# A change to a kernel

A Trainium2 kernel in raw Bass. Each change is traced through the code before it is run; then its result is given, and at the end why.

## The inputs

From the reference program:

~~~python
D_MODEL = 2048
BATCH = 1
SEQ = 256
DEPTH = 1
DEC_BATCH = 8
DEC_SEQ = 16
PAST_LEN = 128
CHUNK = 64
Q_BLOCK = 128
SPARSE_Q_BLOCK = CHUNK
MLA_HEADS = D_MODEL // 256
MLA_NOPE = 128
MLA_ROPE = 64
MLA_V = 128
KV_LORA = 512
DSA_HEADS = D_MODEL // 256
DSA_HEAD_DIM = 128
IDX_HEADS = 16
IDX_DIM = 64
TOPK_MAX = 256
N_BUCKETS = 32
MAX_DISTANCE = 128
ROPE_THETA = 10000.0
EPS = 1e-6
WIDTH_A = MLA_HEADS * MLA_V
WIDTH_B = DSA_HEADS * DSA_HEAD_DIM
MIX_WIDTH = WIDTH_A + WIDTH_B
IN_SPLITS = (MLA_HEADS * (MLA_NOPE + MLA_ROPE), KV_LORA, MLA_ROPE, WIDTH_A,
             WIDTH_B, WIDTH_B, WIDTH_B, IDX_HEADS * IDX_DIM, IDX_DIM, IDX_HEADS, WIDTH_B)
IN_WIDTH = sum(IN_SPLITS)
kernel_name = "hybrid_mla_dsa_streaming_step"
_drawn_inputs = setup_inputs
def setup_inputs(seed: int = 0) -> dict:
    key = jax.random.key(seed)
    ks = jax.random.split(key, 24)
    nrm = lambda k, shape, s=1.0: jax.random.normal(k, shape, jnp.float32) * s
    return {
        "x_prompt": nrm(ks[0], (BATCH, SEQ, D_MODEL)),
        "x_sample": nrm(ks[1], (DEC_BATCH, DEC_SEQ, D_MODEL)),
        "cache_mla_ckv": nrm(ks[2], (DEPTH, DEC_BATCH, PAST_LEN, KV_LORA)),
        "cache_mla_krope": nrm(ks[3], (DEPTH, DEC_BATCH, PAST_LEN, MLA_ROPE)),
        "cache_dsa_k": nrm(ks[4], (DEPTH, DEC_BATCH, PAST_LEN, DSA_HEADS, DSA_HEAD_DIM)),
        "cache_dsa_v": nrm(ks[5], (DEPTH, DEC_BATCH, PAST_LEN, DSA_HEADS, DSA_HEAD_DIM)),
        "cache_idx_k": nrm(ks[6], (DEPTH, DEC_BATCH, PAST_LEN, IDX_DIM)),
        "c_prompt": nrm(ks[7], (BATCH, D_MODEL)),
        "c_sample": nrm(ks[8], (DEC_BATCH, D_MODEL)),
        "w_ada": nrm(ks[9], (DEPTH, D_MODEL, 3 * D_MODEL), 0.5 * D_MODEL ** -0.5),
        "b_ada": nrm(ks[10], (DEPTH, 3 * D_MODEL), 0.02),
        "ln_gain": 1.0 + nrm(ks[11], (DEPTH, D_MODEL), 0.02),
        "w_in": nrm(ks[12], (DEPTH, D_MODEL, IN_WIDTH), D_MODEL ** -0.5),
        "mla_kv_gain": 1.0 + nrm(ks[13], (DEPTH, KV_LORA), 0.02),
        "w_uk": nrm(ks[14], (DEPTH, MLA_HEADS, MLA_NOPE, KV_LORA), KV_LORA ** -0.5),
        "w_uv": nrm(ks[15], (DEPTH, MLA_HEADS, MLA_V, KV_LORA), KV_LORA ** -0.5),
        "rel_bias": nrm(ks[16], (N_BUCKETS, DSA_HEADS), 0.5),
        "out_gain_a": 1.0 + nrm(ks[17], (DEPTH, WIDTH_A), 0.02),
        "out_gain_b": 1.0 + nrm(ks[18], (DEPTH, WIDTH_B), 0.02),
        "w_out": nrm(ks[19], (DEPTH, MIX_WIDTH, D_MODEL), MIX_WIDTH ** -0.5),
        "final_gain": 1.0 + nrm(ks[20], (D_MODEL,), 0.02),
    }
def setup_inputs(seed=0):
    import zlib
    import numpy as np
    out = dict(_drawn_inputs(seed))
    spreads = {}
    factors = {'mla_kv_gain': 7.98,
     'out_gain_a': 156.158,
     'out_gain_b': 162.162,
     'final_gain': 23.331,
     'cache_mla_ckv': 8.0,
     'cache_mla_krope': 8.0}
    for name, (base, spread) in spreads.items():
        noise = np.random.default_rng([zlib.crc32(name.encode()), seed]).standard_normal(out[name].shape)
        drawn = base * np.exp(spread * noise) if base else spread * noise
        out[name] = __import__('jax').numpy.asarray(drawn.astype(out[name].dtype))
    for name, factor in factors.items():
        out[name] = (out[name] * factor).astype(out[name].dtype)
    return out
~~~

## The kernel

This version passes the check below. Parts that the changes do not touch are left out, as marked.

~~~python
from contextlib import ExitStack
import numpy as np
import concourse.bass as bass
from concourse import mybir
F32 = mybir.dt.float32
F32R = mybir.dt.float32r
ALU = mybir.AluOpType
ACT = mybir.ActivationFunctionType
AX = mybir.AxisListType
P = 128
D = 2048
KT = D // P
NT = 3
TOK = NT * P
SEQ, DB, DS, PAST = 256, 8, 16, 128
HEADS, HD, ROPE, LORA = 8, 128, 64, 512
# ... lines 17 to 21 left out
TOPK_P, TOPK_S = min(256, SEQ // 4), min(256, NKEY // 4)
PAD_S = -TOPK_S % 8
# ... lines 24 to 26 left out
MLA_SCALE = float(HD + ROPE) ** -0.5
# ... lines 28 to 49 left out
CHUNKS = chunks()
# ... lines 51 to 79 left out
UNITS = units()
# ... lines 81 to 85 left out
LAST_UNIT = {ch[:2]: UNITS.index((c, KT // ch[2] - 1)) for c, ch in enumerate(CHUNKS)}
def banks():
    out, before, ring = [], [], 0
# ... lines 89 to 103 left out
        before.append([sum(x.count(b) for x in out) for b in mine])
# ... lines 105 to 107 left out
STEP_BANKS = {
    "gains": "S", "bias": "O", "xT": "T", "uvT": "S", "modT": "S", "ckT": "T", "kiT": "S", "qrT": "T", "qrsT": "TO",
    "ukT": "T", "kn": "O", "vm": "O", "mp": "S", "mt": "T", "mv": "O", "ql": "O", "krc": "T",
    "st": "T", "ss": "S", "sp": "S", "so": "O", "oa": "O", "ysq": "O",
    "kic": "T", "ip": "S", "is": "T", "iacc": "O", "kl": "TO", "dp": "S", "dt": "T", "dv": "O",
    "ks": "TO", "ds": "S", "dsp": "S", "dso": "O", "dsoT": "T", "dsn": "O",
# ... lines 114 to 116 left out
def plan():
    rows = [[] for _ in UNITS]
    def put(u, *steps):
        rows[u] += steps
# ... lines 121 to 129 left out
    for g in range(1, 4):
        for t in range(NT):
            put(LAST_UNIT["ada", g - 1] + (3, 5, 11)[t], ("xT", NT * g + t))
    for q in range(4):
        u = LAST_UNIT["ada", q] + 1
# ... lines 135 to 139 left out
    u = LAST_UNIT["ada", 3]
# ... lines 141 to 146 left out
    u = LAST_UNIT["ckv", 0] + 1
    put(u, ("ckn", 0))
    run(u + 1, "ckT", NT)
    u = LAST_UNIT["m1", 0] + 1
# ... lines 151 to 156 left out
    for h in range(HEADS + 1):
        if h < HEADS:
            put(max(u + h - 4, LAST_UNIT["m1", 0] + 5), ("ld_uk", h))
# ... lines 160 to 163 left out
    u = max(u + HEADS + 5, LAST_UNIT["qn", 3] + 1)
# ... lines 165 to 190 left out
    assert u < LAST_UNIT["qi", 0]
    run(u, "osq", 8)
    put(u + 8, ("ysq", 0))
    run(u + 6, "kic", 2)
    u = max(u + 9, LAST_UNIT["ga", 3] + 2)
# ... lines 196 to 199 left out
    u = LAST_UNIT["qi", 3] + 1
# ... lines 201 to 214 left out
    u = max(u + len(ROUNDS), LAST_UNIT["qb", 3] + 1)
# ... lines 216 to 218 left out
    for n in range(DB + 3):
        for kind, lag in (("dsoT", 3), ("dsp", 1), ("dso", 2), ("ds", 0), ("ks", -1)):
# ... lines 221 to 227 left out
            put(u + n, ("ld_vc", n))
    u += DB
    put(u, ("ld_v", 0))
    run(u + 3, "dsn", 2)
    for h in range(HEADS + 2):
        for kind, lag in (("dp", 0), ("dt", 1), ("dv", 2)):
            if 0 <= h - lag < HEADS:
                put(u + h, (kind, h - lag))
# ... lines 236 to 245 stand in the diff
    assert v < w0 + 4
    for i in range(8):
        put(GB3_UNITS[i // 4] + 1 + i % 4 // 2, ("yh", i))
    for i in range(8):
        put(w0 + 1 + i // 2, ("yh", 8 + i))
    put(w0, ("ld_gate", 0))
    put(w0, ("ld_fgain", 0))
    return rows
# ... lines 254 to 270 left out
def rel_bucket(rel):
    n = np.abs(rel)
    large = np.full(n.shape, 8)
# ... lines 274 to 304 left out
def program(nc, i, o, ctx):
# ... lines 306 to 312 left out
    hT_hi = fixed("hT_hi", [P, KT, TOK], F32R)
    hT_lo = fixed("hT_lo", [P, KT, TOK], F32R)
# ... lines 315 to 318 left out
    cs = fixed("cs", [P, KT, 32])
# ... lines 320 to 323 left out
    ones = fixed("ones", [P, P])
# ... lines 325 to 328 left out
    modT = fixed("modT", [P, 2, KT, 9])
    gcol = fixed("gcol", [P, 64])
# ... lines 331 to 336 left out
    def at(name, kib, shape, dt=F32):
        off = u0 + int(kib * 1024)
        assert off + 4 * int(np.prod(shape[1:])) <= 229344, name
        return nc.alloc_sbuf_tensor_at(name, shape, dt, offset=off)
    wuvT = at("wuvT", 0, [P, CB, HEADS * HD])
    x_sb = at("x_sb", 16, [P, NT, D])
    xsT = at("xsT", 40, [P, KT, TOK])
# ... lines 344 to 360 left out
    qnT = at("qnT", 16, [P, HEADS, TOK])
    qrT = at("qrT", 28, [P, 4, SEQ])
    qrsT = at("qrsT", 33, [P, DB, HEADS, DS])
    ckvT = at("ckvT", 37, [P, CB, TOK])
    krT = [at("krT0", 43, [P, TOK]), at("krT1", 94, [P, TOK])]
    kiT = at("kiT", 44.5, [P, TOK])
    knT = at("knT", 46, [P, HEADS, SEQ])
    vm = at("vm", 54, [P, 2, HEADS * HD])
    wuk = at("wuk", 62, [P, 2, LORA])
    wukT = at("wukT", 66, [P, 2, CB, HD])
# ... lines 371 to 373 left out
    o_aT = at("o_aT", 82, [P, HEADS, TOK])
# ... lines 375 to 383 left out
    q_iT = at("q_iT", 16, [P, HEADS, SEQ])
    q_isT = at("q_isT", 24, [P, DB, HEADS, DS])
    idx = at("idx", 33, [P, NT, SEQ])
    work = at("work", 36, [P, NT, SEQ])
    nsel = at("nsel", 39, [P, NT, SEQ])
    mx8 = at("mx8", 42, [P, 8])
    rl = at("rl", 58, [P, 512])
    rls = at("rls", 60, [P, 2, NKEY])
    osq = at("osq", 62, [P, 2, TOK])
# ... lines 393 to 398 stand in the diff
    hankel = at("hankel", 62, [P, HEADS, SEQ])
    vp = at("vp", 28, [P, 2, HEADS * HD])
    o_bT = at("o_bT", 16, [P, HEADS, TOK])
    kcT = at("kcT", 28, [P, HEADS, NKEY])
    vc = at("vc", 42, [P, HEADS * HD])
    vs = at("vs", 12, [P, HEADS * HD])
    dsoS = at("dsoS", 94, [P, 2 * P])
    znew = at("znew", 33, [P, DB, P])
    pnew = [at("pnew0", 37, [P, HEADS // 2, P]),
# ... lines 408 to 414 left out
    ps = [nc.alloc_psum_tensor(f"proj{n}", [P, 512], F32) for n in range(NPB)]
    bank = {n: nc.alloc_psum_tensor(f"bank{n}", [P, 512], F32) for n in "STO"}
# ... lines 417 to 420 left out
    g_d = nc.dram_tensor("gate_scratch", [16, P, TOK], F32).ap()
    sems = {}
    def sem(name):
        if name not in sems:
            sems[name] = ctx.enter_context(nc.semaphore(name))
        return sems[name]
# ... lines 427 to 429 left out
    full = {b: sem(f"bank_{b}_full") for b in "STO"}
# ... lines 431 to 439 left out
    def unit_sources(kind, j, k0, k1):
# ... lines 441 to 453 left out
        c0, w = {"ckv": (CKV0, 512), "kb": (KB0, 512), "vb": (VB0, 512), "ga": (GA0, 256), "qi": (QI0, 256),
                 "gb": (GB0, 256), "qb": (QB0, 256)}[kind]
# ... lines 456 to 469 left out
    def last_unit(u):
        c, k = UNITS[u]
        return k == KT // CHUNKS[c][2] - 1
    def filled(eng, kind, n, b=None):
        b = b or STEP_BANKS[kind][-1]
        eng.wait_ge(full[b], USES[kind, n, b] + 1)
    def emptied(eng, kind, n, b=None):
        b = b or STEP_BANKS[kind][-1]
        eng.wait_ge(free[b], USES[kind, n, b] + 1)
    def moved(eng, kind, j):
        c = CHUNK_OF[kind, j]
        for b, before in zip(BANKS[c], BEFORE[c]):
            eng.wait_ge(proj_free[b], before + 1)
    staged = [ch[:2] for ch in CHUNKS if ch[0] in ("kb", "ga", "vb", "gb")]
# ... lines 484 to 490 left out
    def _(sp):
        sp.dma_start(c_rows[:, 0, :], i["c_sample"].rearrange("j (k p) -> (j k) p", p=P)).then_inc(sem("c_in"), 16)
        sp.dma_start(c_rows[0:KT, 1, :], i["c_prompt"].rearrange("j (k p) -> (j k) p", p=P)).then_inc(sem("c_in"), 16)
        sp.dma_start(eye[:], i["c_eye"]).then_inc(sem("eye_in"), 16)
        for u, (c, k) in enumerate(UNITS):
# ... lines 496 to 500 left out
            if kind in ("m0", "m1"):
                h0 = 4 * (kind == "m1")
                for n in range(per):
                    src = w_in[:, per * k + n, QA0 + 192 * h0:QA0 + 192 * (h0 + 4)]
                    sp.dma_start(dst[:, n, 0:256].rearrange("p (h e) -> p h e", e=ROPE),
                                 src.rearrange("p (h e) -> p h e", e=192)[:, :, P:192]).then_inc(raw_loaded[slot], 16)
            for at0, w, src in unit_sources(kind, j, per * k, per * (k + 1)):
                sp.dma_start(dst[:, :, at0:at0 + w], src).then_inc(raw_loaded[slot], 16)
# ... lines 509 to 515 left out
    def _(pool):
        pool.memset(ones[:], 1.0).then_inc(sem("ones_set"), 1)
        def load(dst, src, name):
            pool.dma_start(dst, src).then_inc(sem(name), 16)
# ... lines 520 to 540 left out
        def bias(_):
            emptied(pool, "bias", 0)
# ... lines 543 to 598 left out
        def ld_g(n):
# ... lines 600 to 605 left out
            stored(pool, "ga" if n < 8 else "gb", n // 2 % 4)
# ... lines 607 to 626 left out
        def ld_vc(b):
            if b == 0:
                stored(pool, "vb", 1)
                pool.wait_ge(sem("nsel_ready"), NT)
                filled(pool, "is", DB - 1)
                load(vs[:], out_rows["vb"][1], "vs_in")
            else:
                filled(pool, "dso", b - 1)
            load(vc[:], i["cache_dsa_v"][0, b].rearrange("s h d -> s (h d)"), "vc_in")
        def ld_res(_):
            filled(pool, "dv", HEADS - 1)
            load(res[:, 0:2, :], x_rows[0], "res_in")
            load(res[:, 2, :], x_rows[1], "res_in")
        def ld_gate(_):
            filled(pool, "dv", HEADS - 1)
            filled(pool, "dsn", 1)
            pool.wait_ge(gate_out, 16 * 8)
            load(gateB[:, 0, :], bass.AP(gate_d.tensor, 0, [[0, P], [1, D]]), "gateB_in")
            for b in range(DB):
                load(gateB[DS * b:DS * (b + 1), 1, :], bass.AP(gate_d.tensor, D * (b + 1), [[0, DS], [1, D]]), "gateB_in")
        def ld_fgain(_):
            stored(pool, "gb", 3)
# ... lines 649 to 652 left out
        for u, (c, k) in enumerate(UNITS):
            kind, j = CHUNKS[c][:2]
            if last_unit(u) and (kind, j) in staged_count:
# ... lines 656 to 660 left out
                else:
                    n = 2 * j + (8 if kind == "gb" else 0)
                    pool.dma_start(g_d[n:n + 2].rearrange("n p t -> p n t"),
                                   stage[:, 0:2, 0:TOK]).then_inc(staged_out, 16)
# ... lines 665 to 672 left out
        stored(pool, "gb", 3)
# ... lines 674 to 677 left out
    def _(act):
        chain = sem("act_chain")
        links = [0]
        def link(ins):
            links[0] += 1
            ins.then_inc(chain, 1)
            act.wait_ge(chain, links[0])
        def copy(out, in_, scale=1.0, func=ACT.Copy, **kw):
            return nc.scalar.activation(out, in_, func, scale=scale, **kw)
# ... lines 687 to 697 left out
        def evict(c, u):
# ... lines 699 to 708 left out
            for n, b in enumerate(BANKS[c]):
                src = ps[b]
                if kind == "ada":
                    if j >= 2:
                        filled(act, "modT", j - 2)
                    ins = copy(modA[:, j % 2, :], src[:, 0:256])
                elif kind == "ckv":
                    ins = copy(ckvn[:, n, :], src[:])
                elif kind in ("m0", "m1"):
                    h0, c0, w = (0, 0, 64) if kind == "m0" else (4, 64, 80)
                    copy(qrr[:, n, h0:h0 + 4, :].rearrange("p h e -> p (h e)"), src[:, 0:256])
                    ins = copy(misc[:, n, c0:c0 + w], src[:, 256:256 + w])
                elif kind == "qn":
                    ins = copy(qnT[:, 2 * j + n, :], src[:, 0:TOK], scale=MLA_SCALE)
                elif kind == "qb":
                    ins = copy(q_bT[:, 2 * j + n, :], src[:, 0:TOK], scale=DSA_SCALE)
                elif kind == "qi":
                    copy(q_iT[:, 2 * j + n, :], src[:, 0:SEQ])
                    ins = copy(q_isT[:, :, 2 * j + n, :], src[:, SEQ:TOK].rearrange("p (b t) -> p b t", t=DS))
                else:
                    w = 512 if nb == NT else TOK
                    ins = copy(stage[:, n, 0:w], src[:, 0:w])
                ins.then_inc(proj_free[b], 1)
        def gains(n):
            filled(act, "gains", n, "S")
            copy(gcol[:], bank["S"][:, 0:64]).then_inc(free["S"], 1)
# ... lines 735 to 737 left out
        def xsq(t):
# ... lines 739 to 741 left out
            nc.scalar.activation(sqx[:, 0, :], x_sb[:, t, 0:D // 2], ACT.Square,
                                 accum_out=stat[:, 2 * t:2 * t + 1]).then_inc(sem("xsq"), 1)
        def xr(_):
            act.wait_ge(sem("xms"), 1)
            nc.scalar.activation(stat[:, 12:15], stat[:, 8:11], ACT.Sqrt).then_inc(sem("xrms"), 1)
# ... lines 747 to 751 left out
        def h(kt):
            act.wait_ge(sem("mod_ready"), kt // MQ + 1)
            link(nc.scalar.activation(xsT[:, kt, 0:SEQ], xsT[:, kt, 0:SEQ], ACT.Identity, scale=modT[:, 1, kt, 0:1],
# ... lines 755 to 757 left out
        def ckn(_):
            moved(act, "ckv", 0)
            for t in range(NT):
                if t:
                    act.wait_ge(sem("csq"), t)
                nc.scalar.activation(sqj[:], ckvn[:, t, :], ACT.Square,
                                     accum_out=stat[:, 16 + t:17 + t]).then_inc(sem("csq"), 1)
            act.wait_ge(sem("cms"), 1)
            nc.scalar.activation(stat[:, 24:27], stat[:, 20:23], ACT.Sqrt).then_inc(sem("crms"), 1)
# ... lines 767 to 778 left out
        def qrT_(t):
            filled(act, "qrT", t, "T")
            copy(qrT[:, :, P * t:P * (t + 1)], bank["T"][:].rearrange("p (k q) -> p k q", q=P),
                 scale=MLA_SCALE).then_inc(free["T"], 1)
        def qrsT_(n):
            for g, b in enumerate("TO"):
                filled(act, "qrsT", n, b)
                for hh in range(4):
                    ins = copy(qrsT[0:ROPE, :, 4 * g + hh, :],
                               bank[b][0:ROPE, P * hh:P * (hh + 1)].rearrange("p (b t) -> p b t", t=DS),
                               scale=MLA_SCALE)
# ... lines 790 to 793 left out
        def expo(e, parts, src=None):
            for p0, w, s0 in parts:
                ins = nc.scalar.activation(probs[:, e, p0:p0 + w], probs[:, e, p0:p0 + w] if src is None else src,
# ... lines 797 to 836 left out
                ins = copy(pnew[n][:, :, DS * b:DS * (b + 1)],
                           bank["S"][:, 2 * P + 64 * n:2 * P + 64 * (n + 1)].rearrange("p (h t) -> p h t", t=DS))
            ins.then_inc(free["S"], 1)
        def dso(b):
            filled(act, "dso", b, "O")
            if b:
                filled(act, "dsoT", b - 1)
            copy(dsoS[:], bank["O"][:, 0:2 * P]).then_inc(free["O"], 1)
        def osq_(n):
# ... lines 846 to 860 stand in the diff
            nc.scalar.activation(gl[:, n % GL, :], gl[:, n % GL, :], ACT.Silu).then_inc(sem("gl_silu"), 1)
        def yh(n):
            if n % 4 == 0:
                act.wait_ge(unit_used, GB3_UNITS[n // 4] + 1)
            act.wait_ge(sem("y_done"), n + 1)
            src = o_aT if n < 8 else o_bT
            copy(hT_hi[:, n, :], src[:, n % 8, :]).then_inc(sem("hT_hi_ready"), 1)
        def kic_(n):
# ... lines 869 to 891 left out
        steps = {"gains": gains, "bias": bias, "xsq": xsq, "xr": xr, "xT": xT, "h": h, "ckn": ckn, "ckT": ckT,
                 "kiT": kiT_,
                 "qrT": qrT_, "qrsT": qrsT_, "vm": vm_, "mp": mp, "mt": mt, "krc": krc_, "st": st, "ss": ss, "sp": sp,
                 "osq": osq_, "ysq": ysq, "y": y, "yh": yh, "kic": kic_, "ip": ip, "is": is_, "kl": kl, "dp": dp,
                 "dt": dt,
                 "ks": ks, "ds": ds, "dsp": dsp, "dso": dso}
        def y_lo(t):
            act.wait_ge(sem("frstd"), t + 1)
            copy(res[:, t, 0:D // 2], res[:, t, 0:D // 2], scale=stat[:, 48 + t:49 + t]).then_inc(sem("y_lo"), 1)
# ... lines 901 to 904 left out
        copy(cs[:, :, 1:9].rearrange("p k j -> p j k"), bank["S"][:, 0:P].rearrange("p (j k) -> p j k", k=KT),
             func=ACT.Silu)
        copy(cs[:, :, 0], bank["S"][:, P:P + KT], func=ACT.Silu).then_inc(sem("cs_ready"), 1)
        for u in range(LEAD):
            split(u)
        for u, (c, k) in enumerate(UNITS):
# ... lines 911 to 917 left out
            if last_unit(u) and CHUNKS[c][0] == "wo":
                j = CHUNKS[c][1]
                for t in range(NT):
# ... lines 921 to 924 left out
                    nc.scalar.activation(sqf[:], res[:, t, 512 * j:512 * (j + 1)], ACT.Square,
                                         accum_out=ssq_y[:, t, j:j + 1]).then_inc(sem("fsq"), 1)
                    if j == 2 and t == NT - 1:
                        copy(stat[:, 63:64], stat[:, 62:63], func=ACT.Sqrt)
                    if j == 3:
                        act.wait_ge(sem("fms"), 1)
                        act.wait_ge(sem("fsq"), n + 1)
                        nc.scalar.activation(stat[:, 56 + t:57 + t], ssq_y[:, t, 3:4], ACT.Sqrt, scale=1.0 / D,
# ... lines 933 to 937 left out
    def _(dve):
        chain = sem("dve_chain")
        links = [0]
        def link(ins):
            links[0] += 1
            ins.then_inc(chain, 1)
            dve.wait_ge(chain, links[0])
        V = nc.vector
# ... lines 946 to 955 left out
        def xsq(t):
            dve.wait_ge(sem("x_in"), 32)
            half = x_sb[:, t, D // 2:D]
            link(V.tensor_tensor_reduce(sqx[:, 1, :], half, half, 1.0, 0.0, ALU.mult, ALU.add,
                                        stat[:, 2 * t + 1:2 * t + 2]))
        def xr(_):
            dve.wait_ge(sem("xsq"), NT)
            sums = stat[:, 0:6].rearrange("p (t g) -> p t g", g=2)
            link(V.tensor_reduce(stat[:, 8:11], sums, AX.X, ALU.add))
            V.tensor_scalar(stat[:, 8:11], stat[:, 8:11], 1.0 / D, EPS, ALU.mult, ALU.add).then_inc(sem("xms"), 1)
            dve.wait_ge(sem("xrms"), 1)
            link(V.reciprocal(stat[:, 12:15], stat[:, 12:15]))
# ... lines 968 to 970 left out
        def uvT(h_):
            filled(dve, "uvT", h_, "S")
            V.tensor_copy(wuvT[:, :, HD * h_:HD * (h_ + 1)],
                          bank["S"][:].rearrange("p (k v) -> p k v", v=HD)).then_inc(free["S"], 1)
        def modT_(n):
            filled(dve, "modT", n)
            part = modT[:, :, MQ * n:MQ * (n + 1), :]
            emptied(dve, "gains", 0)
            b_cols = gcol[:, 32:64].rearrange("p (a k) -> p a k", a=2)[:, :, MQ * n:MQ * (n + 1)]
            for a in range(2):
                ins = V.tensor_tensor(part[:, a], bank["S"][:, P * a:P * (a + 1)].rearrange("p (k j) -> p k j", j=32)[:, :, 0:9],
                                      b_cols[:, a].unsqueeze(2).broadcast_to([P, MQ, 9]), ALU.add)
            ins.then_inc(free["S"], 1)
            emptied(dve, "modT", n)
# ... lines 985 to 987 left out
        def h(kt):
            dve.wait_ge(sem("mod_ready"), kt // MQ + 1)
            emptied(dve, "xT", NT * (kt // MQ) + NT - 1)
            smp = xsT[:, kt, SEQ:TOK].rearrange("p (b t) -> p b t", t=DS)
            link(V.tensor_tensor(smp, smp, modT[:, 1, kt, 1:9].unsqueeze(2).broadcast_to([P, DB, DS]), ALU.mult))
            V.tensor_tensor(smp, smp, modT[:, 0, kt, 1:9].unsqueeze(2).broadcast_to([P, DB, DS]),
                            ALU.add).then_inc(sem("h_ready"), 1)
# ... lines 995 to 998 left out
        def ckn(_):
            dve.wait_ge(sem("csq"), NT)
            V.tensor_scalar(stat[:, 20:23], stat[:, 16:19], 1.0 / LORA, EPS, ALU.mult, ALU.add).then_inc(sem("cms"), 1)
            dve.wait_ge(sem("crms"), 1)
            link(V.reciprocal(stat[:, 24:27], stat[:, 24:27]))
# ... lines 1004 to 1007 left out
        def rotate(out, src, cos, sin, w):
            t = [rt[:, n, 0:w] for n in range(4)]
            if len(src.shape) == 4:
                t = [a.rearrange("p (t h e) -> p t h e", t=src.shape[1], e=32) for a in t]
# ... lines 1012 to 1014 left out
            V.tensor_tensor(t[0], src[..., 0:32], cos, ALU.mult)
            V.tensor_tensor(t[1], src[..., 32:64], sin, ALU.mult)
            V.tensor_tensor(t[2], src[..., 32:64], cos, ALU.mult)
            link(V.tensor_tensor(t[3], src[..., 0:32], sin, ALU.mult))
            V.tensor_tensor(out[..., 0:32], t[0], t[1], ALU.subtract)
            return V.tensor_tensor(out[..., 32:64], t[2], t[3], ALU.add)
        def rk(_):
# ... lines 1022 to 1028 left out
            link(rotate(krd[:, :, 0, :], misc[:, :, 0:ROPE], cossin[:, 0], cossin[:, 1], NT * 32))
# ... lines 1030 to 1037 left out
        def ukT(h_):
            filled(dve, "ukT", h_, "T")
            V.tensor_copy(wukT[:, h_ % 2], bank["T"][:].rearrange("p (k n) -> p k n", n=HD)).then_inc(free["T"], 1)
        def kn(h_):
            filled(dve, "kn", h_, "O")
            V.tensor_copy(knT[:, h_, :], bank["O"][:, 0:SEQ]).then_inc(free["O"], 1)
        def prompt_max(kind, h_, mask):
            filled(dve, kind, h_, "S")
            e = h_ % 2
            for p0, w, s0 in ((0, P, 0), (P, 2 * P, 1)):
                ins = V.tensor_tensor_reduce(probs[:, e, p0:p0 + w], bank["S"][:, p0:p0 + w], mask(p0, w), 1.0,
                                             -BIG, ALU.add, ALU.max, stat[:, 40 + 2 * e + s0:41 + 2 * e + s0])
# ... lines 1050 to 1054 left out
            link(V.reciprocal(stat[:, 44 + 2 * e:46 + 2 * e], stat[:, 36 + 2 * e:38 + 2 * e]))
# ... lines 1056 to 1066 left out
            V.tensor_copy(o_aT[:, h_, 0:SEQ], bank["O"][:, 0:SEQ]).then_inc(free["O"], 1)
        def dv(h_):
            filled(dve, "dv", h_, "O")
            V.tensor_copy(o_bT[:, h_, 0:SEQ], bank["O"][:, 0:SEQ]).then_inc(free["O"], 1)
# ... lines 1071 to 1074 left out
        def krc_(n):
            if n == 0:
                V.memset(krcT[ROPE:P].rearrange("p b s -> p (b s)"), 0.0)
                V.memset(probsT[:, :, P:2 * P], 0.0)
                V.tensor_copy(krcT[0:ROPE, :, P:NKEY],
                              krT[0][0:ROPE, SEQ:TOK].rearrange("p (b t) -> p b t", t=DS)).then_inc(sem("krc_new"), 1)
# ... lines 1081 to 1087 left out
        def sample_max(kind, b):
            filled(dve, kind, b, "S")
            e = b % 2
            V.tensor_reduce(stat[:, 32 + 2 * e:33 + 2 * e], bank["S"][:, 0:NKEY], AX.X, ALU.max,
                            negate=True).then_inc(sem(kind + "_max"), 1)
            dve.wait_ge(free["S"], USES[kind, b, "S"] + 1)
            link(V.reciprocal(stat[:, 44 + 2 * e:45 + 2 * e], stat[:, 36 + 2 * e:37 + 2 * e]))
            scale = stat[:, 44 + 2 * e:45 + 2 * e]
            if kind == "ss":
                V.tensor_scalar(probs[:, e, 0:NKEY], probs[:, e, 0:NKEY], scale, None,
                                ALU.mult).then_inc(sem("ss_probs"), 1)
            else:
                V.tensor_scalar(probs[:, e, 0:P], probs[:, e, 0:P], scale, None, ALU.mult)
                V.tensor_scalar(znew[:, b, DS * b:DS * (b + 1)], probs[:, e, P:NKEY], scale, None,
# ... lines 1102 to 1105 left out
            sample_max("ds", b)
        def so(b):
            filled(dve, "so", b, "O")
            V.tensor_copy(qlT[:, :, b, :], bank["O"][:].rearrange("p (k q) -> p k q", k=CB)).then_inc(free["O"], 1)
        def oa(n):
            filled(dve, "oa", n, "O")
            V.tensor_copy(o_aT[:, 4 * n:4 * n + 4, SEQ:TOK],
                          bank["O"][:].rearrange("p (h q) -> p h q", q=P)).then_inc(free["O"], 1)
# ... lines 1114 to 1129 stand in the diff
        def yh(n):
            src = o_aT if n < 8 else o_bT
            dve.wait_ge(sem("hT_hi_ready"), KT + n + 1)
            V.tensor_tensor(hT_lo[:, n, :], src[:, n % 8, :], hT_hi[:, n, :].bitcast(F32),
                            ALU.subtract).then_inc(sem("hT_ready"), 1)
        def wsel_(_):
            dve.wait_ge(sem("wsel_zero"), 1)
            dve.wait_ge(sem("wcol_in"), 16 * HEADS)
# ... lines 1138 to 1142 left out
        def kic_(n):
            if n == 0:
                V.tensor_copy(kicT[:, :, P:NKEY],
                              kiT[:, SEQ:TOK].rearrange("p (b t) -> p b t", t=DS)).then_inc(sem("kic_new"), 1)
        def ip(n):
            if n == 0:
                V.tensor_copy(idx[:, 0, 0:P], negmask[:, 0:P])
                link(V.tensor_copy(idx[:, 1, :], negmask[:, P:3 * P]))
            dve.wait_ge(free["S"], USES["ip", n, "S"] + 1)
            t, per, w = (1, 2, SEQ) if n < 8 else (0, 4, P)
            for q, g in enumerate(index_heads(n)):
                ins = V.scalar_tensor_tensor(out=idx[:, t, 0:w], in0=rl[:, w * q:w * (q + 1)],
                                             scalar=wis[:, t, g:g + 1], in1=idx[:, t, 0:w],
                                             op0=ALU.mult, op1=ALU.add)
                if q < per - 1:
                    link(ins)
            ins.then_inc(sem("ip_sum"), 1)
            dve.wait_ge(sem("ip_sum"), n + 1)
        def iacc(b):
            if b == DB - 1:
                filled(dve, "iacc", b, "O")
                link(V.memset(idx[:, 2, NKEY:NKEY + PAD_S], BIG))
                V.tensor_copy(idx[:, 2, 0:NKEY], bank["O"][:, 0:NKEY]).then_inc(free["O"], 1)
                emptied(dve, "iacc", b)
        def tk(n):
            t, r0, nr = ROUNDS[n]
            w = {0: P, 1: SEQ, 2: NKEY + PAD_S}[t]
            total = (TOPK_P if t < 2 else TOPK_S + PAD_S) // 8
            for r in range(r0, r0 + nr):
                src, dst = (idx, work) if r % 2 == 0 else (work, idx)
                link(V.max(mx8[:], src[:, t, 0:w]))
                link(V.match_replace(dst[:, t, 0:w], mx8[:], src[:, t, 0:w], TAKEN))
            if r0 + nr == total:
# ... lines 1176 to 1181 left out
        def ks(b):
            if b == 0:
                emptied(dve, "iacc", DB - 1)
# ... lines 1185 to 1187 left out
                link(V.memset(qbd[:], 0.0))
# ... lines 1189 to 1194 left out
            V.tensor_copy(kcT[:, 4:8, 0:P], bank["O"][:].rearrange("p (h s) -> p h s", s=P)).then_inc(free["O"], 1)
# ... lines 1196 to 1202 left out
        def dsn(n):
            emptied(dve, "dsoT", DB - 1)
            filled(dve, "dsn", n)
            out = o_bT[:, 4 * n:4 * n + 4, SEQ:TOK]
            V.tensor_tensor(out, out, bank["O"][:].rearrange("p (h q) -> p h q", q=P), ALU.add).then_inc(free["O"], 1)
        steps = {"h": h, "hl": hl, "dsn": dsn, "xsq": xsq, "xr": xr, "uvT": uvT, "modT": modT_, "ckn": ckn, "rk": rk, "rq": rq,
                 "ukT": ukT,
                 "kn": kn, "mp": mp, "dp": dp, "mv": mv, "dv": dv, "ql": ql, "krc": krc_, "st": st, "ss": ss, "ds": ds,
                 "so": so, "oa": oa, "osq": osq_, "ysq": ysq, "y": y, "yh": yh, "wsel": wsel_, "kic": kic_, "ip": ip,
                 "iacc": iacc,
                 "tk": tk, "kl": kl, "ks": ks, "dsoT": dsoT}
        link(V.memset(stat[:], 0.0))
        V.memset(stat[:, 62:63], EPS).then_inc(sem("stat_set"), 1)
        V.memset(cs[:], 0.0).then_inc(sem("cs_zero"), 1)
        def last_norm(t):
            dve.wait_ge(sem("frms"), t + 1)
            rstd = stat[:, 48 + t:49 + t]
            V.reciprocal(rstd, stat[:, 56 + t:57 + t]).then_inc(sem("frstd"), 1)
# ... lines 1221 to 1227 left out
        for u, (c, k) in enumerate(UNITS):
# ... lines 1229 to 1231 left out
            if last_unit(u) and kind == "gate":
                dve.wait_ge(unit_used, u + 1)
                dve.wait_ge(sem("gate_b_in"), 64)
                V.tensor_tensor(modA[:, j, :], ps[4][:, 0:256], modA[:, j, :], ALU.add).then_inc(proj_free[4], 1)
# ... lines 1236 to 1240 left out
            if kind == "wo":
                cols = slice(512 * j, 512 * (j + 1))
                if j == 0:
                    dve.wait_ge(sem("res_in"), 32)
                    dve.wait_ge(sem("fgain_in"), 16)
                    dve.wait_ge(sem("gateB_in"), 16 * (DB + 1))
                for t, b in enumerate(BANKS[c]):
# ... lines 1248 to 1254 left out
                    V.tensor_tensor(res[:, t, cols], res[:, t, cols], gtmp[:, t, :],
                                    ALU.add).then_inc(sem("res_ready"), 1)
# ... lines 1257 to 1264 left out
                if j == 2:
                    link(V.tensor_reduce(stat[:, 52:55], ssq_y[:, :, 0:3], AX.X, ALU.add))
                    V.tensor_scalar(stat[:, 52:55], stat[:, 52:55], 1.0 / D, EPS, ALU.mult,
                                    ALU.add).then_inc(sem("fms"), 1)
        last_norm(NT - 1)
    @block.tensor
    def _(pe):
        mm, tr = nc.tensor.matmul, nc.tensor.transpose
        def take(kind, n, b):
            if USES[kind, n, b]:
                pe.wait_ge(free[b], USES[kind, n, b])
            return bank[b]
        def products(u):
# ... lines 1278 to 1289 left out
            if (kind, j) in (("kb", 0), ("ga", 0)) or kind == "wo":
                pe.wait_ge(sem("hT_ready"), per * (k + 1) + (KT if kind == "wo" else 0))
# ... lines 1292 to 1322 left out
        def gains(n):
            pe.wait_ge(sem("small_in"), 96)
            tr(take("gains", n, "S")[:, 0:64], gains_in[0:64, :], eye[0:64, 0:64]).then_inc(full["S"], 1)
        def bias(n):
            mm(take("bias", n, "O")[0:HEADS, :], relb[0:32, :], onehot[0:32, :], start=True,
               stop=True).then_inc(full["O"], 1)
        def xT(n):
# ... lines 1330 to 1335 left out
            ins.then_inc(full["T"], 1)
        def uvT(h_):
# ... lines 1338 to 1341 left out
            ins.then_inc(full["S"], 1)
        def modT_(n):
# ... lines 1344 to 1347 left out
            ins.then_inc(full["S"], 1)
        def ckT(t):
# ... lines 1350 to 1353 left out
            ins.then_inc(full["T"], 1)
        def kiT_(t):
            pe.wait_ge(sem("rk_ready"), 1)
            out = take("kiT", t, "S")
            tr(out[:, 0:P], krd[:, t].rearrange("p a e -> p (a e)"), eye[:])
            tr(out[:, P:2 * P], kid[:, t].rearrange("p a e -> p (a e)"), eye[:]).then_inc(full["S"], 1)
        def qrT_(t):
            pe.wait_ge(sem("rq_ready"), t + 1)
            out = take("qrT", t, "T")
            for q in range(4):
                ins = tr(out[:, P * q:P * (q + 1)], qro[:, t, 2 * q:2 * q + 2, :].rearrange("p h e -> p (h e)"), eye[:])
            ins.then_inc(full["T"], 1)
        def qrsT_(n):
            pe.wait_ge(sem("rq_ready"), NT)
            for g, b in enumerate("TO"):
                out = take("qrsT", n, b)
                for hh in range(4):
                    ins = tr(out[0:ROPE, P * hh:P * (hh + 1)], qro[:, 2, 4 * g + hh, :], eye[:])
                ins.then_inc(full[b], 1)
        def ukT(h_):
            pe.wait_ge(sem(f"wuk_in{h_ % 2}"), 16 * (h_ // 2 + 1))
            out = take("ukT", h_, "T")
            for q in range(CB):
                ins = tr(out[:, P * q:P * (q + 1)], wuk[:, h_ % 2, P * q:P * (q + 1)], eye[:])
            ins.then_inc(full["T"], 1)
        def kn(h_):
# ... lines 1380 to 1382 left out
            out = take("kn", h_, "O")
            for q in range(CB):
                ins = mm(out[:, 0:SEQ], wukT[:, h_ % 2, q, :], ckvT[:, q, 0:SEQ], start=q == 0, stop=q == CB - 1)
            ins.then_inc(full["O"], 1)
        def vm_(n):
            out = take("vm", n, "O")
# ... lines 1389 to 1391 left out
            for q in range(CB):
                ins = mm(out[:], ckvT[:, q, P * t:P * (t + 1)], wuvT[:, q, 512 * g:512 * (g + 1)], start=q == 0,
                         stop=q == CB - 1)
            ins.then_inc(full["O"], 1)
        def prompt_T(kind, scores, h_):
            pe.wait_ge(sem(scores + "_probs"), h_ + 1)
            out = take(kind, h_, "T")
            for q in range(3):
                ins = tr(out[:, P * q:P * (q + 1)], probs[:, h_ % 2, P * q:P * (q + 1)], eye[:])
            ins.then_inc(full["T"], 1)
        def prompt_values(kind, probs_kind, h_, v):
            pe.wait_ge(free["T"], USES[probs_kind, h_, "T"] + 1)
            out = take(kind, h_, "O")
            cols = slice(HD * h_, HD * (h_ + 1))
            mm(out[:, 0:SEQ], v[:, 0, cols], probsT[:, h_ % 2, 0:SEQ], start=True, stop=False)
            mm(out[:, P:SEQ], v[:, 1, cols], probsT[:, h_ % 2, SEQ:3 * P], start=False,
               stop=True).then_inc(full["O"], 1)
        def mp(h_):
# ... lines 1410 to 1413 left out
            out = take("mp", h_, "S")
            for t, c0, w in ((0, 0, P), (1, P, 2 * P)):
                rows = slice(P * t, P * (t + 1))
                mm(out[:, c0:c0 + w], qnT[:, h_, rows], knT[:, h_, 0:w], start=True, stop=False)
                ins = mm(out[:, c0:c0 + w], qrT[:, h_ // 2, rows], krT[h_ % 2][:, 0:w], start=False, stop=True)
            ins.then_inc(full["S"], 1)
# ... lines 1420 to 1423 left out
        def ql(h_):
            n = HEADS + h_
            pe.wait_ge(sem(f"wuk_in{n % 2}"), 16 * (n // 2 + 1))
            out = take("ql", h_, "O")
            for q in range(CB):
                ins = mm(out[:, P * q:P * (q + 1)], wuk[:, n % 2, P * q:P * (q + 1)], qnT[:, h_, SEQ:TOK], start=True,
                         stop=True)
            ins.then_inc(full["O"], 1)
        def krc_(n):
            pe.wait_ge(sem("krc_in"), 16)
            out = take("krc", n, "T")
            for q in range(4):
                ins = tr(out[0:ROPE, P * q:P * (q + 1)], krc[:, 4 * n + q, :], eye[:])
            ins.then_inc(full["T"], 1)
        def st(b):
            pe.wait_ge(sem(f"ckvc_in{b % 4}"), 16 * (b // 4 + 1))
            out = take("st", b, "T")
            for q in range(CB):
                ins = tr(out[:, P * q:P * (q + 1)], ckvc[:, b % 4, P * q:P * (q + 1)], eye[:])
            ins.then_inc(full["T"], 1)
        def ss(b):
# ... lines 1445 to 1449 left out
            out = take("ss", b, "S")
            for q in range(CB):
                mm(out[:, 0:NKEY], qlT[:, q, b, :], ckvcT[:, b % 2, q, :], start=q == 0, stop=False)
            mm(out[:, 0:NKEY], qrsT[:, b].rearrange("p h t -> p (h t)"), krcT[:, b, :], start=False,
               stop=True).then_inc(full["S"], 1)
        def sp(b):
            pe.wait_ge(sem("ss_probs"), b + 1)
            out = take("sp", b, "S")
            tr(out[:, P:2 * P], probs[:, b % 2, 0:P], eye[:])
            tr(out[0:DS, 2 * P:3 * P], probs[:, b % 2, P:NKEY], eye[:]).then_inc(full["S"], 1)
        def so(b):
            pe.wait_ge(free["S"], USES["sp", b, "S"] + 1)
            pe.wait_ge(sem(f"cnew_in{b % 2}"), 16 * (b // 2 + 1))
            out = take("so", b, "O")
            for q in range(CB):
                cols = slice(P * q, P * (q + 1))
                mm(out[:, cols], ckvc[:, b % 4, cols], probsT[:, b % 2, 0:P], start=True, stop=False)
                ins = mm(out[:, cols], cnew[:, b % 2, cols], probsT[:, b % 2, P:2 * P], start=False, stop=True)
            ins.then_inc(full["O"], 1)
        def oa(n):
            out = take("oa", n, "O")
            for q4 in range(4):
                h_ = 4 * n + q4
                for q in range(CB):
                    ins = mm(out[:, P * q4:P * (q4 + 1)], wuvT[:, q, HD * h_:HD * (h_ + 1)],
                             qlT[:, q, :, DS * h_:DS * (h_ + 1)], start=q == 0, stop=q == CB - 1)
# ... lines 1476 to 1482 stand in the diff
            for q in range(4):
                ins = tr(out[:, P * q:P * (q + 1)], kic[:, 4 * n + q].rearrange("p a e -> p (a e)"), eye[:])
            ins.then_inc(full["T"], 1)
        def ip(n):
            out = take("ip", n, "S")
            if n == 0:
                for j in range(4):
                    moved(pe, "qi", j)
            t, per, w = (1, 2, SEQ) if n < 8 else (0, 4, P)
            for q, g in enumerate(index_heads(n)):
                r = slice(IE * (g % 2), IE * (g % 2 + 1))
                ins = mm(out[:, w * q:w * (q + 1)], q_iT[r, g // 2, P * t:P * (t + 1)], kiT[r, 0:w], start=True,
                         stop=True)
            ins.then_inc(full["S"], 1)
        def is_(b):
            out = take("is", b, "T")
# ... lines 1499 to 1501 left out
            for a in range(2):
# ... lines 1503 to 1506 left out
                ins = mm(out[:, NKEY * a:NKEY * (a + 1)], q_isT[r, b].rearrange("p h t -> p (h t)"), kicT[r, b, :],
                         start=True, stop=True)
            ins.then_inc(full["T"], 1)
        def iacc(b):
            if b == 0:
                take("iacc", b, "O")
                pe.wait_ge(sem("wsel_ready"), 1)
            pe.wait_ge(free["T"], USES["is", b, "T"] + 1)
            for a in range(2):
                ins = mm(bank["O"][:, 0:NKEY], wsel[:, b, a, :], rls[:, a, :], start=b == a == 0,
                         stop=b == DB - 1 and a == 1)
            ins.then_inc(full["O"] if b == DB - 1 else sem("iacc_pe"), 1)
        def keys_T(kind, n, slot):
            pe.wait_ge(sem(f"kload_in{slot % 2}"), 16 * (slot // 2 + 1))
            for g, b in enumerate("TO"):
                out = take(kind, n, b)
                for q in range(4):
                    h_ = 4 * g + q
                    ins = tr(out[:, P * q:P * (q + 1)], kload[:, slot % 2, HD * h_:HD * (h_ + 1)], eye[:])
                ins.then_inc(full[b], 1)
# ... lines 1527 to 1530 left out
        def dp(h_):
# ... lines 1532 to 1537 left out
            out = take("dp", h_, "S")
            for t, c0, w in ((0, 0, P), (1, P, 2 * P)):
                mm(out[:, c0:c0 + w], rev[:, 0, :], hankel[:, h_, SEQ - w:SEQ], start=True, stop=False)
                ins = mm(out[:, c0:c0 + w], q_bT[:, h_, P * t:P * (t + 1)], kT[:, h_, 0:w], start=False, stop=True)
            ins.then_inc(full["S"], 1)
        def dt(h_):
            prompt_T("dt", "dp", h_)
        def dv(h_):
            if h_ == 0:
                pe.wait_ge(sem("vp_in"), 16)
            prompt_values("dv", "dt", h_, vp)
        def ds(b):
# ... lines 1550 to 1554 left out
            out = take("ds", b, "S")
# ... lines 1556 to 1559 left out
            for r in quads:
                mm(out[r, 0:NKEY], rev[:, 1, r], hankel_s[:], start=True, stop=False)
            for r in quads:
                mm(out[r, 0:NKEY], rep[:, b, r], nsel[:, 2, 0:NKEY], start=False, stop=False)
            for m in range(2):
                for g, r in enumerate(quads):
                    ins = mm(out[r, 0:NKEY], qbd[:, 2 * g + m, :], kcT[:, 2 * g + m, :], start=False, stop=m == 1)
            ins.then_inc(full["S"], 1)
        def dsp(b):
            pe.wait_ge(sem("ds_probs"), b + 1)
            out = take("dsp", b, "S")
            tr(out[:, P:2 * P], probs[:, b % 2, 0:P], eye[:])
            tr(out[:, 2 * P:3 * P], znew[:, b, :], eye[:]).then_inc(full["S"], 1)
        def dso(b):
            emptied(pe, "dsp", b)
            pe.wait_ge(sem("vc_in"), 16 * (b + 1))
            out = take("dso", b, "O")
            for m in range(2):
                for g in range(4):
                    r, cols = slice(32 * g, 32 * (g + 1)), slice(HD * (2 * g + m), HD * (2 * g + m + 1))
                    ins = mm(out[r, P * m:P * (m + 1)], probsT[:, b % 2, r], vc[:, cols], start=True, stop=True)
            ins.then_inc(full["O"], 1)
        def dsoT(b):
            emptied(pe, "dso", b)
            out = take("dsoT", b, "T")
            for m in range(2):
                ins = tr(out[:, P * m:P * (m + 1)], dsoS[:, P * m:P * (m + 1)], eye[:])
            ins.then_inc(full["T"], 1)
        def dsn(n):
            pe.wait_ge(sem("vs_in"), 16)
            emptied(pe, "dsp", DB - 1)
            out = take("dsn", n, "O")
            for q in range(4):
                h_ = 4 * n + q
                ins = mm(out[:, P * q:P * (q + 1)], vs[:, HD * h_:HD * (h_ + 1)], pnew[n][:, q, :], start=True,
                         stop=True)
            ins.then_inc(full["O"], 1)
        steps = {"gains": gains, "bias": bias, "xT": xT, "uvT": uvT, "modT": modT_, "ckT": ckT, "kiT": kiT_, "qrT": qrT_,
                 "qrsT": qrsT_, "ukT": ukT, "kn": kn, "vm": vm_, "mp": mp, "mt": mt, "mv": mv, "ql": ql, "krc": krc_,
                 "st": st, "ss": ss, "sp": sp, "so": so, "oa": oa, "ysq": ysq, "kic": kic_, "ip": ip, "is": is_,
                 "iacc": iacc, "kl": kl, "ks": ks, "dp": dp, "dt": dt, "dv": dv, "ds": ds, "dsp": dsp, "dso": dso, "dsoT": dsoT,
# ... lines 1601 to 1604 left out
        tr(bank["S"][:, P:P + KT], c_rows[0:KT, 1, :], eye[0:KT, 0:KT]).then_inc(sem("cT_pe"), 1)
# ... lines 1606 to 1640 left out
~~~

## The check

Each version is built for the chip and then run in the instruction-level simulator with its race detector on. The run must end, and the outputs must be finite and agree with the reference within bounds. A version can fail by a data race, a semaphore race, a deadlock, NaN or inf, wrong values, a read of memory that it has not written, or a refusal by the build. The simulator fills memory that was never written with NaN and refuses most reads of bytes that still belong to an earlier tile.

## Change 1, to the kernel above

~~~diff
--- before.py
+++ after.py
@@ -236,10 +236,10 @@
     u += HEADS + 2
     put(u + 1, ("ld_res", 0))
     for i in range(8):
-        put(u + 1 + i // 2, ("osq", 8 + i))
-    put(u + 6, ("ysq", 1))
+        put(max(u - 7 + i, u - 5), ("osq", 8 + i))
+    put(u + 1, ("ysq", 1))
     for i in range(8):
-        v = max(u + 7 + i // 2, LAST_UNIT["gb", i // 2] + (6 if i >= 6 else 2))
+        v = max(u + 2 + i // 2, LAST_UNIT["gb", i // 2] + (6 if i >= 6 else 2))
         put(v - 2 - (i >= 6), ("ld_g", 8 + i))
         put(v, ("y", 8 + i))
     w0 = FIRST_UNIT["wo", 0]
@@ -393,6 +393,9 @@
     ysum = at("ysum", 65, [P, TOK])
     rstd_y = at("rstd_y", 65, [P, TOK])
     gl = at("gl", 66.5, [P, GL, TOK])
+    osqs = [osq, at("osq_b", 42, [P, 2, TOK])]
+    ysums = [ysum, at("ysum_b", 59, [P, TOK])]
+    rstds = [rstd_y, at("rstd_y_b", 59, [P, TOK])]
     q_bT = at("q_bT", 46, [P, HEADS, TOK])
     kT = at("kT", 0, [P, HEADS, TOK])
     kload = at("kload", 62, [P, 2, HEADS * HD])
@@ -846,15 +849,17 @@
             src = o_aT if n < 8 else o_bT
             if n == 0:
                 emptied(act, "oa", 1)
+            if n >= 8:
+                emptied(act, "dv", n - 8)
             if n == 8:
-                emptied(act, "dv", HEADS - 1)
                 emptied(act, "dsn", 1)
+                filled(act, "dso", DB - 1)
             if n % 8 >= 2:
                 act.wait_ge(sem("sq_summed"), 7 * (n // 8) + max(n % 8 - 2, 1))
-            nc.scalar.activation(osq[:, n % 2, :], src[:, n % 8, :], ACT.Square).then_inc(sem("osq_ready"), 1)
+            nc.scalar.activation(osqs[n // 8][:, n % 2, :], src[:, n % 8, :], ACT.Square).then_inc(sem("osq_ready"), 1)
         def ysq(g):
             filled(act, "ysq", g)
-            nc.scalar.activation(rstd_y[:], bank["O"][:, 0:TOK], ACT.Sqrt, scale=1.0 / (HEADS * HD),
+            nc.scalar.activation(rstds[g][:], bank["O"][:, 0:TOK], ACT.Sqrt, scale=1.0 / (HEADS * HD),
                                  bias=stat[:, 62:63]).then_inc(free["O"], 1)
         def y(n):
             act.wait_ge(sem(f"gl_in{n % GL}"), 16 * (n // GL + 1))
@@ -1114,16 +1119,16 @@
         def osq_(n):
             dve.wait_ge(sem("osq_ready"), n + 1)
             if n % 8:
-                V.tensor_tensor(ysum[:], osq[:, 0, :] if n % 8 == 1 else ysum[:], osq[:, n % 2, :],
-                                ALU.add).then_inc(sem("sq_summed"), 1)
+                sq, total = osqs[n // 8], ysums[n // 8]
+                V.tensor_tensor(total[:], sq[:, 0, :] if n % 8 == 1 else total[:], sq[:, n % 2, :], ALU.add).then_inc(sem("sq_summed"), 1)
                 dve.wait_ge(sem("sq_summed"), 7 * (n // 8) + n % 8)
         def ysq(g):
             emptied(dve, "ysq", g)
-            link(V.reciprocal(rstd_y[:], rstd_y[:]))
+            link(V.reciprocal(rstds[g][:], rstds[g][:]))
         def y(n):
             src = o_aT if n < 8 else o_bT
             blk = src[:, n % 8, :]
-            link(V.scalar_tensor_tensor(out=blk, in0=blk, scalar=gcol[:, KT + n:KT + n + 1], in1=rstd_y[:],
+            link(V.scalar_tensor_tensor(out=blk, in0=blk, scalar=gcol[:, KT + n:KT + n + 1], in1=rstds[n // 8][:],
                                         op0=ALU.mult, op1=ALU.mult))
             dve.wait_ge(sem("gl_silu"), n + 1)
             V.tensor_tensor(blk, blk, gl[:, n % GL, :], ALU.mult).then_inc(sem("y_done"), 1)
@@ -1476,7 +1481,7 @@
             ins.then_inc(full["O"], 1)
         def ysq(g):
             pe.wait_ge(sem("sq_summed"), 7 * (g + 1))
-            mm(take("ysq", g, "O")[:, 0:TOK], ones[:], ysum[:], start=True, stop=True).then_inc(full["O"], 1)
+            mm(take("ysq", g, "O")[:, 0:TOK], ones[:], ysums[g][:], start=True, stop=True).then_inc(full["O"], 1)
         def kic_(n):
             pe.wait_ge(sem("kic_in"), 32)
             out = take("kic", n, "T")
~~~

### Trace

**Step 1. Hunks in order.**
- `plan()`: `osq` 8..15 go to `max(u - 7 + i, u - 5)`, `ysq` 1 from `u + 6` to `u + 1`, and the floor of `y` 8..15 from `u + 7` to `u + 2`.
- New tensors: `osq_b` at 42 KiB, `ysum_b` and `rstd_y_b` at 59 KiB, all indexed by half.
- ACT `osq_`: per-head `emptied(act, "dv", n - 8)`; at n = 8 the waits on `dsn` 1 and on `filled(act, "dso", DB - 1)`; writes to `osqs[n // 8]`.
- ACT `ysq`, DVE `osq_`/`ysq`/`y` and PE `ysq`: the same renaming. Bank O and semaphores `osq_ready`, `sq_summed` are unchanged.

**Step 2. Schedule.** With base u and `u += HEADS + 2`, `dv` h sits at u-8+h, so `dv` 0 is at u-8 and `dv` 7 at u-1. `osq` 8, 9, 10 are at u-5, `osq` 11 at u-4, `osq` 15 at u. Head i is squared no earlier than the unit after its `dv` i: `dv` 3 at u-5, `osq` 11 at u-4; `dv` 7 at u-1, `osq` 15 at u. `dsn` 0 and 1 are at u-7 and u-6, before `osq` 8. `ysq` 1 at u+1 follows `osq` 15, and `y` 8 at u+2 or later follows `ysq` 1.

**Step 3. Can the new interleaving deadlock?** In unit u-5 the rows hold `dp` 5, `dt` 4, `dv` 3 and then `osq` 8..10, since the `put` of `osq` comes after the loop. ACT at `osq` 8 waits for `dv` 0, `dsn` 1 and `dso` DB-1, all placed earlier. ACT at `osq` 10 waits `sq_summed` >= 7 + max(0, 1) = 8; DVE reaches `osq` 9 after its own `dp` 5 and `dv` 3, which depend on PE and ACT steps already ahead of `osq`. PE `ysq` 1 waits for 14, reached at `osq` 15. No cycle appears in the printed lines.

**Step 4. Slots of `osq_b`.** n = 10 rewrites slot 0 after count 8, the sum made at n = 9 that read slots 0 and 1. n = 11 rewrites slot 1, also after 8. n = 12 needs 9, the sum of n = 10 that read slot 0. n = 15 needs 12, the sum of n = 13. Each reuse is covered by `max(n % 8 - 2, 1)`.

**Step 5. Source data.** `osq` n reads `o_bT[:, n - 8, :]`. Columns 0:SEQ are written by DVE `dv`, whose `tensor_copy` increments `free["O"]`, which `emptied(act, "dv", n - 8)` awaits. Columns SEQ:TOK are finished by the `dsn` adds, awaited at n = 8 and covering later n on the same queue. Both halves are ordered.

**Step 6. `ysum_b` and `rstd_y_b`, 59 to 60.5 KiB.** `q_bT` is 8·384·4 = 12 KiB, 46 to 58, and `hankel` and `kload` start at 62. The overlap is with `rl` (58 to 60) and `rls` (60 to 61.125 for NKEY = 144). `rl` is last read by DVE itself in `ip`, with its `ip_sum` wait. `rls` is last read by PE `iacc` DB-1, for which `emptied(dve, "iacc", b)` stands. DVE writes the sum after that. PE reads it after 14 and ACT overwrites it after `filled(act, "ysq", 1)`. The printed tenants close it; the declarations between are left out.

**Step 7. `osq_b`, 42 to 45 KiB, against earlier tenants.** `vc` spans 42 to 46, last read by PE `dso` DB-1. The new `filled(act, "dso", DB - 1)` closes that. `mx8` at 42 had already been followed by `vc`. `nsel` is 39 to 42 and does not reach.

**Step 8. `osq_b` against later tenants.** Who writes 42 to 45 next? `res` is loaded by `ld_res` at u+1. Its declaration is left out, so its place can only be bounded. It holds [P, 3, 2048] of fp32, 24 KiB (`res[:, 0:2, :]`, `res[:, 2, :]`, columns up to 4·512). At that time these are live: `o_bT` 16 to 28, `o_aT` 82 to 94, `gl` from 66.5, and in the passing kernel `osq` and `rstd_y` at 62 to 66.5, used from u+1 on without any wait against `ld_res`. A tensor of 24 KiB between 28 and 62 must start at 28 to 38 and therefore covers 38 to 52, all of 42 to 45. Below 16 and between 66.5 and 82 there is no room. Placement above 94 is not excluded by a printed line, yet the wait `filled(pool, "dv", HEADS - 1)` indicates that `res` takes bytes freed by the `dp`/`dv` reads, such as `vp` at 28 to 36 or `q_bT` at 46 to 58.

**Step 9. Is `ld_res` ordered after the `osq_b` accesses?** Its only wait is `filled(pool, "dv", HEADS - 1)`: PE has finished `dv` 7. `osq` 15 starts later than that point, because `emptied(act, "dv", 7)` needs the DVE copy made after the same PE signal. DVE then reads `osq_b` slots for n = 15. So the DMA into `res` and the ACT write and DVE read of `osq_b` are all released by the same `dv` 7 event, with nothing between them. The diff leaves `ld_res` alone. Pool's queue position at u+1 adds no order with ACT or DVE: the Trainium skill's overview describes the engines as independent, synchronized only through semaphores. `ld_g` 8, possibly ahead on the queue, is partly left out; its printed wait is `stored`, about the stage. Before the change the squares stood at 62, outside the range, so the missing wait was harmless.

**Step 10. Remaining places.** `gl` from 66.5 overlaps `hankel` up to 70; `ld_g` 8 moves to u at the earliest, after `dp` 7 at u-3 in plan order, but its waits are left out. Operands are plain fp32 SBUF tensors on ACT, DVE and PE, all legal. Bank O order comes from `USES`, derived from the plan.

**Step 11. Weighing.** Arithmetic, slot reuse, `vc` and deadlock checks close. What remains open is 42 to 45 KiB: the residual load is released by `dv` 7 while `osq` 15 still has to write and DVE still has to read there. The printed sizes leave almost no other place for `res`. The expected failure is a data race between the `ld_res` DMA and the last `osq_b` accesses; the one doubt is the unseen address of `res`.

Verdict before the run: it fails with a data race (chance of passing: 24 in 100).

### Result

The version failed with a data race.

~~~text
RaceCondition: Single-core race (core 0)
WRITE(res_143) without proper synchronization with prior op READ(osq_b_126) which is DVE instruction #729, but this WRITE is only synchronized with DVE instructions through #728. The current op is SDMA packets on SWDGE queue 0 (qPoolDynamic) engines 0,1,2,3,4,5,6,7,8,9,10,11,12,13,14,15 (#136 on engine 0).
Prior Instruction I-3657 : DVE TensorTensor wait:S[osq_ready]>=14 out=[dt.float32@ysum_b_127_set:[[384, 128], [1, 384]]] in=[dt.float32@ysum_b_127_set:[[384, 128], [1, 384]], dt.float32@osq_b_126_set+384:[[768, 128], [1, 384]]] op=AluOpType.add  update:S[sq_summed]++1
Current Instruction I-1054 :  PL DMACopy wait:S[bank_O_full]>=71 out=[dt.float32@res_143_set:[[6144, 128], [2048, 2], [1, 2048]]] in=[dt.float32@in_x_prompt_set:[[2048, 128], [262144, 2], [1, 2048]]] queue=qPoolDynamic mode=Copy oob_is_err=True cce_op=AluOpType.bypass single_packet=False ant_dge_precooked=False  update:S[res_in]+=16
~~~

## Trying a fix

Step 9 found it: `bank_O_full>=71` is the wait of `ld_res`, the `filled` wait on `dv` 7; `osq_ready>=14` is DVE's wait at n = 13, reading slot 1 of `osq_b`. The load must wait for all fourteen counts of `sq_summed`, last raised at n = 15.

~~~diff
--- before.py
+++ after.py
@@ -639,4 +639,5 @@
         def ld_res(_):
             filled(pool, "dv", HEADS - 1)
+            pool.wait_ge(sem("sq_summed"), 14)
             load(res[:, 0:2, :], x_rows[0], "res_in")
             load(res[:, 2, :], x_rows[1], "res_in")
~~~

Count 14 follows DVE's last read of `osq_b`, and DVE's waits on `osq_ready` place ACT's squares before it, so both residual loads come after every access. `osq` 15 is at u and `ld_res` at u+1; no printed wait of the squares needs later Pool work, so a deadlock is unlikely. The remaining risk is a second fault hidden behind this one: a left-out tenant of 59 to 60.5 KiB, or the earlier `ld_g` 8. Chance of passing: 77 in 100.

The patched version passed the check.

The run confirms that the wait for count 14 closes the reported race and brings no deadlock in the simulator; the patched version was not run on a chip. For the first load, the one that the report names, it is a cure without surplus order: the fourteenth count is the one for n = 15, the last reader of `osq_b`. Whether the second load, `res[:, 2, :]`, needs the wait too cannot be read from the printed lines. What it gives up is the overlap of the residual load with the last sums. The two risks at the end of the forecast rested on left-out lines and did not show.

## Why change 1 failed

Bytes that other engines read or wrote may be rewritten only after waits that, directly or through a chain, cover their last reader and writer. That follows from the code, where `ld_res` and the squares run on separate queues. In the passing kernel the `dv` 7 wait sufficed because the squares stood at 62 KiB, outside `res`. On a chip the engines are ordered only by semaphores, as the Trainium skill's overview states, so the load could replace squares before they are summed, or a late square could overwrite the residual; not run.

The trace in hindsight. Steps 8 and 9 decided it and hold: step 8 bounded `res` over 42 to 45 KiB, and step 9 found only the `dv` 7 wait before the load. Step 9 followed `osq` 15, whereas the report names the earlier read at n = 13; the added wait covers both. The address of `res` was inferred, since its declaration is left out; the message settles the overlap with `osq_b`. Steps 3, 6 and 10 rested partly on unseen lines for deadlock, the 59 KiB buffers and `gl`; the patched version keeps all of these and passes in the simulator. Step 6 named only `rl` and `rls` as the overlap at 59 KiB; the printed `xsT` (40 to 64 KiB) and `vm` (54 to 62 KiB) held those bytes earlier as well.

To carry over. When a change moves a scratch buffer onto other bytes, list the later writes into those bytes, by DMA or by an engine, including ones the diff leaves alone, and check that their waits cover the scratch's last reader and writer.
